# A change to a kernel

A Trainium2 kernel in raw Bass. Each change is traced through the code before it is run; then its result is given, and at the end why.

## The inputs

From the reference program:

~~~python
D_MODEL = 1024
BATCH = 1
SEQ = 512
DEPTH = 1
DEC_BATCH = 1
DEC_SEQ = 32
PAST_LEN = 1024
CHUNK = 64
Q_BLOCK = 128
ML_CHUNK = CHUNK
ML_HEADS = 4
ML_DK = 128
ML_DV = 128
SC_W = 512
CONV_W = 3
DA_HEADS = 4
DA_DQK = 64
DA_DV = 2 * DA_DQK
BR_W = 512
N_BRANCH = 3
D_FF = 2816
EPS = 1e-6
SPLIT_SIZES = (ML_HEADS * ML_DK, ML_HEADS * ML_DK, ML_HEADS * ML_DV, ML_HEADS * ML_DV, ML_HEADS, ML_HEADS,
               SC_W, SC_W, SC_W,
               DA_HEADS * 2 * DA_DQK, DA_HEADS * 2 * DA_DQK, DA_HEADS * DA_DV,
               N_BRANCH * D_MODEL)
IN_WIDTH = sum(SPLIT_SIZES)
kernel_name = "hybrid_mlstm_shortconv_diffattn_stream_step"
_drawn_inputs = setup_inputs
def setup_inputs(seed: int = 0) -> dict:
    key = jax.random.key(seed)
    ks = jax.random.split(key, 24)
    nrm = jax.random.normal
    f = jnp.float32
    return {
        "x_prompt": nrm(ks[0], (BATCH, SEQ, D_MODEL), f),
        "x_sample": nrm(ks[1], (DEC_BATCH, DEC_SEQ, D_MODEL), f),
        "cache_k": nrm(ks[2], (DEPTH, DEC_BATCH, PAST_LEN, DA_HEADS, 2 * DA_DQK), f),
        "cache_v": nrm(ks[3], (DEPTH, DEC_BATCH, PAST_LEN, DA_HEADS, DA_DV), f),
        "state_C": 0.1 * nrm(ks[4], (DEPTH, DEC_BATCH, ML_HEADS, ML_DK, ML_DV), f),
        "state_n": 0.1 * nrm(ks[5], (DEPTH, DEC_BATCH, ML_HEADS, ML_DK), f),
        "state_m": 0.5 * nrm(ks[6], (DEPTH, DEC_BATCH, ML_HEADS), f),
        "state_conv": nrm(ks[7], (DEPTH, DEC_BATCH, CONV_W - 1, SC_W), f),
        "state_ffn": nrm(ks[8], (DEPTH, DEC_BATCH, CONV_W - 1, 2 * D_FF), f),
        "norm1": 1.0 + 0.02 * nrm(ks[9], (DEPTH, D_MODEL), f),
        "w_in": nrm(ks[10], (DEPTH, D_MODEL, IN_WIDTH), f) * D_MODEL ** -0.5,
        "b_if": jnp.stack([0.1 * nrm(ks[11], (DEPTH, ML_HEADS), f),
                           3.0 + 0.1 * nrm(ks[12], (DEPTH, ML_HEADS), f)], axis=1),
        "ml_norm": 1.0 + 0.02 * nrm(ks[13], (DEPTH, ML_HEADS, ML_DV), f),
        "w_sc_conv": nrm(ks[14], (DEPTH, CONV_W, SC_W), f) * CONV_W ** -0.5,
        "da_lambda": 0.1 * nrm(ks[15], (DEPTH, 4, DA_DQK), f),
        "da_norm": 1.0 + 0.02 * nrm(ks[16], (DEPTH, DA_DV), f),
        "w_branch": nrm(ks[17], (DEPTH, N_BRANCH, BR_W, D_MODEL), f) * BR_W ** -0.5,
        "w_out": nrm(ks[18], (DEPTH, D_MODEL, D_MODEL), f) * D_MODEL ** -0.5,
        "norm2": 1.0 + 0.02 * nrm(ks[19], (DEPTH, D_MODEL), f),
        "w_up": nrm(ks[20], (DEPTH, D_MODEL, 2 * D_FF), f) * D_MODEL ** -0.5,
        "w_fconv": nrm(ks[21], (DEPTH, CONV_W, 2 * D_FF), f) * CONV_W ** -0.5,
        "w_down": nrm(ks[22], (DEPTH, D_FF, D_MODEL), f) * D_FF ** -0.5,
        "norm_f": 1.0 + 0.02 * nrm(ks[23], (D_MODEL,), f),
    }
def setup_inputs(seed=0):
    import zlib
    import numpy as np
    out = dict(_drawn_inputs(seed))
    spreads = {}
    factors = {'state_n': 3.988,
     'state_m': 3.271,
     'ml_norm': 8.0,
     'da_norm': 7.165,
     'norm2': 2.753,
     'norm_f': 2.909}
    for name, (base, spread) in spreads.items():
        noise = np.random.default_rng([zlib.crc32(name.encode()), seed]).standard_normal(out[name].shape)
        drawn = base * np.exp(spread * noise) if base else spread * noise
        out[name] = __import__('jax').numpy.asarray(drawn.astype(out[name].dtype))
    for name, factor in factors.items():
        out[name] = (out[name] * factor).astype(out[name].dtype)
    return out
~~~

## The kernel

This version passes the check below. Parts that the changes do not touch are left out, as marked.

~~~python
import concourse.bass as bass
from concourse import mybir
from contextlib import ExitStack
F32 = mybir.dt.float32
F32R = mybir.dt.float32r
ALU = mybir.AluOpType
ACT = mybir.ActivationFunctionType
AX = mybir.AxisListType
P = 128
DM = 1024
KD = DM // P
TP, TS, PAST = 512, 32, 1024
S0 = TP + 4
T = S0 + TS
HALF = T // 2
TILES = [(0, P), (P, P), (2 * P, P), (3 * P, P), (S0, TS)]
H = 4
BW = 512
DFF = 2816
JF = DFF // P
JU = 2 * JF
EPS = 1e-6
LAM_INIT = 0.2
NEG = -1e30
NRAW, NSPLIT = 2, 3
GROUP = KD * P
W_IN_AT = dict(mq=0, mk=512, mv=1024, mo=1536, sb=2056, sc=2568, sx=3080, dq=3592, dk=4104, dv=4616)
GATES_AT, BRANCH_AT = 2048, 5128
ML_ORDER = (4, 0, 1, 2, 3)
def streaming_encoder_step(nc, x_prompt, x_sample, cache_k, cache_v, state_C, state_n, state_m, state_conv,
# ... lines 31 to 35 left out
    def add(kind, *a):
        block_of[(kind, *a)] = len(block_of)
        ORDER.append((kind, a, block_of[(kind, *a)]))
    def unit(kind, *a):
        ORDER.append((kind, a, None))
# ... lines 41 to 78 left out
    fill = [("mo", 3)] + [(s, 0, j) for j in range(KD) for s in ("gt", "pr")]
# ... lines 80 to 111 left out
    BY_DVE = {"small", "xT", "tok", "gtr", "sx", "sb", "pr", "wo", "up", "dn", "state"}
    drained, count = {}, {"act": 0, "dve": 0}
    for kind, a, n in ORDER:
# ... lines 115 to 121 left out
        if kind in W_IN_AT or kind == "wo":
# ... lines 123 to 133 left out
    for kind, a, n in ORDER:
# ... lines 135 to 146 left out
    AHEAD = NSPLIT - 1
    tmp_slot, tmp_before, tmp_done, holder = {}, {}, {}, [None, None]
    def tmp_user(key, sem_name, value, slot=None):
        slot = (len(tmp_slot)) % 2 if slot is None else slot
        tmp_slot[key], tmp_before[key], tmp_done[key] = slot, holder[slot], (sem_name, value)
        holder[slot] = (sem_name, value)
    n_yl = 0
    for kind, a, n in ORDER:
        if kind in ("wo", "dn"):
# ... lines 156 to 159 left out
        elif kind in ("mo", "sb"):
# ... lines 161 to 171 left out
    with ctx:
        def sem(name):
            return ctx.enter_context(nc.semaphore(name))
        def up32(n):
            return (n + 31) // 32 * 32
        top = [up32(nc.sbuf_base)]
        def place(name, shape, at=None, dt=F32):
            size = 4
            for n in shape[1:]:
                size *= n
            here = top[0] if at is None else at
            if at is None:
                top[0] += up32(size)
                assert top[0] <= nc.sbuf_top, top[0] - nc.sbuf_top
            return nc.alloc_sbuf_tensor_at(name, shape, dt, offset=here)
        def span(floats):
            at = top[0]
            top[0] += up32(4 * floats)
            return at
        D = ctx.enter_context(nc.psum_tensor("D", [P, 4, 512], F32))
        X = ctx.enter_context(nc.psum_tensor("X", [P, 4, 512], F32))
        raw = place("raw", [P, NRAW, 2 * GROUP])
        w_h = place("w_h", [P, NSPLIT, GROUP], dt=F32R)
        w_l = place("w_l", [P, NSPLIT, GROUP], dt=F32R)
        xT = place("xT", [P, KD, T])
        H_AT = span(2 * KD * T)
        h_h = place("h_h", [P, KD, T], H_AT, F32R)
        h_l = place("h_l", [P, KD, T], H_AT + 4 * KD * T, F32R)
        tmp = place("tmp", [P, 2, T])
        ident = place("ident", [P, P])
        mean_w = place("mean_w", [P, P])
        causal = place("causal", [P, P])
        vec = place("vec", [P, 49])
        hist = place("hist", [P, 2, JU])
        fcw = place("fcw", [P, 3, JU])
        conv_last = place("conv_last", [P, 2, 2, 4])
        b_i, b_f, m_s = place("b_i", [H, 1]), place("b_f", [H, 1]), place("m_s", [H, 1])
        neg_lam = place("neg_lam", [P, 1])
        lam_e = place("lam_e", [P, 2])
        m_half = place("m_half", [P, 1])
        eps = place("eps", [P, 1])
# ... lines 213 to 222 left out
        M_AT, G_AT, K_AT = span(KD * T), span(KD * T), span(7360)
        Q_AT, DQ_AT, DK_AT, DV_AT, WORK_AT = span(4 * T), span(4 * T), span(4 * T), span(2560), span(2564)
        assert top[0] <= nc.sbuf_top, top[0] - nc.sbuf_top
        END_AT = top[0]
# ... lines 227 to 231 left out
        x_t = place("x_t", [P, 4, DM], K_AT)
        x_s = place("x_s", [TS, DM], G_AT)
        diag = place("diag", [P, 5, P], DK_AT + up32(4 * T))
        hn_x = place("hn_x", [P, 4, T], Q_AT)
        ssum = {1: place("ssum1", [P, T], DK_AT), 2: place("ssum2", [P, T], H_AT)}
        rstd = [place("rstd0", [P, T], DK_AT)[:], tmp[:, 1, :],
                place("rstd2", [P, T], H_AT + up32(4 * T))[:]]
        f_tmp = place("f_tmp", [P, 2, T], M_AT)
        k_out = place("k_out", [P, 5, 512], M_AT + 8 * T)
        sel = place("sel", [H, H, P], M_AT + 8 * T + 4 * 2560)
        rows_t = place("rows", [H, 8, T], G_AT)
        row = {nm: rows_t[:, i, :] for i, nm in enumerate(("lf", "ig", "cum", "m", "u", "g", "inter", "em"))}
        mkT = place("mkT", [P, 4, T], K_AT)
        mk_tok = place("mk_tok", [P, 5, H, P], K_AT + 16 * T)
        mv_tok = place("mv_tok", [P, 5, H, P + 1], K_AT + 16 * T + 4 * 2560)
        ml_junk = tmp[:, 0, :]
        mqT = place("mqT", [P, 4, T], Q_AT)
        dqT = place("dqT", [P, 4, T], DQ_AT)
        dkT = place("dkT", [P, 4, T], DK_AT)
# ... lines 251 to 266 left out
        A_AT = K_AT + up32(8 * (T + 2)) + 16 * T
# ... lines 268 to 280 left out
        FF_AT = M_AT + 8 * JF * T
        ups = place("ups", [P, 2, T + 2], FF_AT)
        acc = place("acc", [P, 2, 2, T], FF_AT + up32(8 * (T + 2)))
        ffn_last = place("ffn_last", [P, 2, 2, JU], FF_AT + up32(8 * (T + 2)) + 16 * T)
        assert FF_AT + up32(8 * (T + 2)) + 16 * T + 16 * JU <= END_AT
        Y_AT = H_AT + 2 * up32(4 * T)
        fst = place("fst", [P, 2, P], Y_AT)
        cst = place("cst", [16, P], Y_AT + 1024)
        yst = place("yst", [P, 4, DM], Y_AT + 1536)
        yst_s = place("yst_s", [TS, DM], Y_AT + 1536 + 16 * DM)
        assert Y_AT + 1536 + 20 * DM <= H_AT + 8 * KD * T
        sems = {}
        for nm in ("norm_mm sq_x rs_x diag_ready late_in acc_ready dense_done act_drained dve_drained small_in xs_in const_ready sq_done "
                   "sq_added rstd_ready rows_act rows_dve ml_scores ml_w ml_qi ml_pt ml_kw ml_num ml_c ml_rd ml_ssq "
                   "ml_rr ml_hn ml_ht ml_hm hl_dve hl_pool hn_dve hh_act wh_ready wl_ready part_used ck_in cv_in y_v y_h y_split yc_split "
                   "merged_v merged_h merged_split silu_done gh_ready gl_ready conv_done ck_tr ck_dve ck_act at_s at_mx at_exp at_wd at_tr at_wt at_o at_sq at_rr "
                   "at_on at_ot at_yc th_ready u_ready conv_kept merged_added hist_ready g_ready "
                   "lam_dve lam_act state_out y_out y_ready dve_chain act_chain pool_chain cst_ready yc_spare out_k out_v out_m out_C").split():
            sems[nm] = sem(nm)
        x_in = [sem(f"x_in{c}") for c in range(4)]
        raw_in = [sem(f"raw_in{i}") for i in range(NRAW)]
        S = sems
        def wait_drained(eng, n):
            e, v = drained[n]
            eng.wait_ge(S[e + "_drained"], v)
        def wait_tmp_free(eng, key):
            if tmp_before[key]:
                name, v = tmp_before[key]
                eng.wait_ge(S[name], v)
        def tmp_of(key):
            return tmp[:, tmp_slot[key], :]
        def dbuf(n):
            return D[:, 2 * (n % 2):2 * (n % 2) + 2, 0:HALF]
        def two(ap):
            return ap.rearrange("p (a b) -> p a b", a=2)
        def src_tok(name, j):
            return {"mk": mkT[:, j, :], "mv": f_tmp[:, j % 2, :], "dk": dkT[:, j, :], "dv": f_tmp[:, j % 2, :]}[name]
        def raw_view(g):
            item, k0, m, c0 = GROUPS[g]
            slot = raw[:, ITEMS.index(item) % NRAW, :]
            if item[0] == "if":
                return slot[:, 0:KD * 2 * H].rearrange("p (k f) -> p k f", k=KD)
            width = {"pr": 512, "dn": P}.get(item[0], 256)
            kc = {"pr": 4, "dn": 11}.get(item[0], KD)
            return slot[:, 0:kc * width].rearrange("p (k f) -> p k f", k=kc)[:, k0:k0 + m, c0:c0 + P]
        def split_view(w, g):
            m, f = GROUPS[g][2], 36 if GROUPS[g][0][0] == "if" else P
            return w[:, g % NSPLIT, 0:m * f].rearrange("p (k f) -> p k f", k=m)
        def wait_raw(eng, g):
            i = ITEMS.index(GROUPS[g][0])
            eng.wait_ge(raw_in[i % NRAW], 16 * (i // NRAW + 1))
        def wait_split_slot(eng, g):
            if g >= NSPLIT:
                name, v = group_used[g - NSPLIT]
                eng.wait_ge(S[name], v)
        def splits(n):
            return range(first_group[n] + AHEAD, first_group.get(n + 1, len(GROUPS)) + AHEAD)
        block = ctx.enter_context(nc.Block())
        @block.sync
        def _(sp):
            for c in range(4):
                sp.dma_start(x_t[:, c, :], x_prompt[0, P * c:P * c + P, :]).then_inc(x_in[c], 16)
            def small(dst, src):
                sp.dma_start(dst, src).then_inc(S["small_in"], 16)
            blocks = lambda ap: ap.rearrange("(j f) -> j f", f=P)
            for i, item in enumerate(ITEMS):
# ... lines 347 to 393 left out
            sp.wait_ge(S["state_out"], 64)
        @block.gpsimd
        def _(pool):
            g = nc.gpsimd
            chain = [0]
            def link(ins):
                chain[0] += 1
                ins.then_inc(S["pool_chain"], 1)
                pool.wait_ge(S["pool_chain"], chain[0])
            link(g.memset(ident[:], 0.0))
            g.affine_select(out=ident[:], in_=ident[:], compare_op=ALU.not_equal, fill=1.0, base=0,
                            pattern=[[-1, P]], channel_multiplier=1).then_inc(S["const_ready"], 1)
            g.memset(mean_w[:], 1.0 / DM).then_inc(S["const_ready"], 1)
            g.memset(xT[:, :, TP:S0], 0.0).then_inc(S["const_ready"], 1)
            link(g.memset(causal[:], 0.0))
            g.affine_select(out=causal[:], in_=causal[:], compare_op=ALU.is_ge, fill=NEG, base=0,
                            pattern=[[1, P]], channel_multiplier=-1).then_inc(S["const_ready"], 1)
            g.memset(eps[:], EPS).then_inc(S["const_ready"], 1)
            g.memset(m_half[:], -0.5).then_inc(S["const_ready"], 1)
            g.memset(C_p[:], 0.0).then_inc(S["const_ready"], 1)
            link(g.memset(sel[0:H], 0.0))
            g.affine_select(out=sel[0:H], in_=sel[0:H], compare_op=ALU.not_equal, fill=1.0, base=0,
                            pattern=[[-1, H], [0, P]], channel_multiplier=1).then_inc(S["const_ready"], 1)
            def rstd_small(x, scale, out, done):
                link(g.tensor_scalar(x, x, 1.0 / P, EPS, ALU.mult, ALU.add))
                link(g.tensor_tensor(x, x, m_half[0:x.shape[0], 0:1].to_broadcast(list(x.shape)), ALU.pow))
                g.tensor_tensor(out, x, scale, ALU.mult).then_inc(S[done], 1)
            def low_g(j):
                pool.wait_ge(S["gh_ready"], j + 1)
                g.tensor_tensor(g_l[:, j, :], acc[:, 0, j % 2, :], g_h[:, j, :].bitcast(F32), ALU.subtract)\
                    .then_inc(S["gl_ready"], 1)
            for kind, a, n in ORDER:
                if kind == "xT":
                    c, L = a[0], TILES[a[0]][1]
                    pool.wait_ge(S["sq_x"], c + 1)
                    s = ssx[0:L, c:c + 1]
                    link(g.tensor_scalar(s, s, 1.0 / DM, EPS, ALU.mult, ALU.add))
                    g.tensor_tensor(s, s, m_half[0:L, 0:1], ALU.pow).then_inc(S["rs_x"], 1)
                elif kind in ("wo", "dn"):
                    r = {"wo": 1, "dn": 2}[kind]
                    done = KD * (r - 1) + a[0]
                    pool.wait_ge(S["sq_done"], done + 1)
                    if a[0] == 0:
                        g.tensor_copy(ssum[r][:], tmp_of(("sq", r, 0))).then_inc(S["sq_added"], 1)
# ... lines 438 to 443 left out
                elif kind == "ml" and a[0] == 0:
                    u, c = a[1], ML_ORDER[a[1]]
                    L = TILES[c][1]
                    pool.wait_ge(S["ml_w"], u + 1)
                    if u >= 1:
                        pool.wait_ge(S["ml_num"], u)
                    wait_drained(pool, block_of[("tok", ("mk", 3))])
                    g.tensor_tensor(kw[0:L], mk_tok[0:L, c], w_ml[0:L, :, L - 1:L].to_broadcast([L, H, P]),
                                    ALU.mult).then_inc(S["ml_kw"], 1)
                elif kind == "ml" and a[0] == 1:
                    u, c = a[1], ML_ORDER[a[1]]
                    L = TILES[c][1]
                    pool.wait_ge(S["ml_ssq"], u + 1)
                    rstd_small(ssq[0:L, :], rden[0:L, :], rr[0:L, :], "ml_rr")
                    if c >= 3:
                        pool.wait_ge(S["ml_c"], u + 1)
                        Cn, oC, on_ = (C_p, p_C, p_n) if c == 3 else (C_s, s_C, s_n)
                        pool.dma_start(oC[0, 0].rearrange("h d e -> d h e"), Cn[:, :, 0:P]).then_inc(S["out_C"], 16)
                        pool.dma_start(on_[0, 0].rearrange("h d -> d h").unsqueeze(2), Cn[:, :, P:P + 1],
                                       allow_slow_non_contiguous=True)\
                            .then_inc(S["out_C"], 16)
                elif kind == "tok" and a[0] in (("dk", 3), ("dv", 3)):
                    wait_drained(pool, n)
                    tok, op, os, so = (k_out, p_k, s_k, "out_k") if a[0][0] == "dk" else \
                        (dv_tok[:].rearrange("p c h d -> p c (h d)"), p_v, s_v, "out_v")
                    pool.dma_start(op[0, 0].rearrange("(c p) h d -> p c (h d)", p=P), tok[:, 0:4, :])\
                        .then_inc(S[so], 16)
                    pool.dma_start(os[0, 0].rearrange("t h d -> t (h d)"), tok[0:TS, 4, :]).then_inc(S[so], 16)
                elif kind == "gtr":
                    pool.wait_ge(S["rows_dve"], 6)
                    pool.dma_start(p_m[0, 0].unsqueeze(1), row["m"][:, TP - 1:TP],
                                   allow_slow_non_contiguous=True).then_inc(S["out_m"], 16)
                    pool.dma_start(s_m[0, 0].unsqueeze(1), row["m"][:, T - 1:T],
                                   allow_slow_non_contiguous=True).then_inc(S["out_m"], 16)
                elif kind == "sx":
                    j = a[0]
                    pool.wait_ge(S["u_ready"], j + 1)
                    g.tensor_copy(conv_last[:, 0, :, j], u_c[:, j % 2, TP:TP + 2])
                    g.tensor_copy(conv_last[:, 1, :, j], u_c[:, j % 2, T:T + 2]).then_inc(S["conv_kept"], 1)
# ... lines 483 to 497 left out
                elif kind == "at" and a[0] == 3:
# ... lines 499 to 507 left out
                    link(g.tensor_copy(yh, src))
                    g.tensor_tensor(yl, src, yh.bitcast(F32), ALU.subtract).then_inc(S["yc_split"], 1)
                elif kind == "at" and a[0] == 0 and a[1] == 1:
                    for y in (yc_h, yc_l):
                        last = g.memset(y[:, :, TP:S0].bitcast(F32), 0.0)
                    last.then_inc(S["yc_spare"], 1)
                elif kind == "norm" and a[0] == 0:
                    for j in range(1, KD, 2):
                        pool.wait_ge(S["hh_act"], j + 1)
                        g.tensor_tensor(h_l[:, j, :], hn_x[:, j % 4, :], h_h[:, j, :].bitcast(F32), ALU.subtract)\
                            .then_inc(S["hl_pool"], 1)
                    g.memset(mv_tok[:, :, :, P:P + 1], 1.0).then_inc(S["const_ready"], 1)
                elif kind == "up":
                    j, part = a
# ... lines 522 to 543 left out
        def _(act):
            sc = nc.scalar
            chain = [0]
            def link(ins):
                chain[0] += 1
                ins.then_inc(S["act_chain"], 1)
                act.wait_ge(S["act_chain"], chain[0])
            act.dma_start(x_s[0:TS, :], x_sample[0]).then_inc(S["xs_in"], 16)
            for c, (_, L) in enumerate(TILES):
                act.wait_ge(x_in[c] if c < 4 else S["xs_in"], 16)
                if c >= 1:
                    act.wait_ge(S["sq_x"], c)
                sc.activation(tmp[0:L].rearrange("p a b -> p (a b)")[:, 0:DM], (x_t[:, c, :] if c < 4 else x_s[0:TS, :]),
                              ACT.Square, accum_out=ssx[0:L, c:c + 1]).then_inc(S["sq_x"], 1)
            def late(dst, src):
                act.dma_start(dst, src, allow_slow_non_contiguous=True).then_inc(S["late_in"], 16)
            late(b_i[:], b_if[0, 0].unsqueeze(1))
            late(b_f[:], b_if[0, 1].unsqueeze(1))
# ... lines 562 to 565 left out
            def split(g):
                wait_raw(act, g)
                wait_split_slot(act, g)
                src, dst = raw_view(g), split_view(w_h, g)
                if GROUPS[g][0][0] == "if":
                    sc.activation(dst[:, :, 0:H], src[:, :, 0:H], ACT.Copy)
                    sc.activation(dst[:, :, 32:36], src[:, :, H:2 * H], ACT.Copy).then_inc(S["wh_ready"], 1)
                else:
                    sc.activation(dst, src, ACT.Copy).then_inc(S["wh_ready"], 1)
            def high_g(j):
                act.wait_ge(S["g_ready"], j + 1)
                sc.activation(g_h[:, j, :], acc[:, 0, j % 2, :], ACT.Copy).then_inc(S["gh_ready"], 1)
            for g in range(AHEAD):
                split(g)
            def square_block(r, j, n):
                wait_drained(act, n)
                wait_tmp_free(act, ("sq", r, j))
                sc.activation(tmp_of(("sq", r, j)), xT[:, j, :], ACT.Square).then_inc(S["sq_done"], 1)
            for kind, a, n in ORDER:
# ... lines 585 to 756 left out
                elif kind == "up":
# ... lines 758 to 763 left out
                    sc.activation(acc[:, part, j % 2, :], ups[:, m % 2, 2:T + 2], ACT.Copy, scale=fcw[:, 2, jj:jj + 1])\
                        .then_inc(S["acc_ready"], 1)
                    if part == 1:
                        act.wait_ge(S["conv_done"], up_index[(j, 0)] + 1)
# ... lines 768 to 774 left out
                elif kind == "yT":
                    j = a[0]
                    act.wait_ge(S["dense_done"], n + 1)
                    b = 2 * (n % 2)
                    sc.activation(yst[:, :, P * j:P * j + P], D[:, b, :].rearrange("p (c f) -> p c f", c=4), ACT.Copy)
                    sc.activation(yst_s[0:TS, P * j:P * j + P], D[0:TS, b + 1, 0:P], ACT.Copy)\
                        .then_inc(S["act_drained"], 1)
        @block.vector
        def _(dve):
            v = nc.vector
            chain = [0]
            def link(ins):
                chain[0] += 1
                ins.then_inc(S["dve_chain"], 1)
                dve.wait_ge(S["dve_chain"], chain[0])
            def split(g):
# ... lines 791 to 793 left out
                if GROUPS[g][0][0] == "if":
# ... lines 795 to 798 left out
                    v.tensor_tensor(lo[:, :, 32:36], src[:, :, H:2 * H], hi[:, :, 32:36].bitcast(F32),
                                    ALU.subtract).then_inc(S["wl_ready"], 1)
                else:
                    dve.wait_ge(S["wh_ready"], g + 1)
                    v.tensor_tensor(lo, src, hi.bitcast(F32), ALU.subtract).then_inc(S["wl_ready"], 1)
            def combine(u, p0, p1):
                s = psum_p[:, u % 2, :]
                dve.wait_ge(S["at_exp"], u + 2)
                if u == 0:
                    dve.wait_ge(S["lam_dve"], 3)
                link(v.reciprocal(rsum[:, u % 4, :], s))
                link(v.scalar_tensor_tensor(out=kap[:], in0=s[:, 0:1], scalar=rsum[:, u % 4, 1:2], in1=neg_lam[:],
                                            op0=ALU.mult, op1=ALU.mult))
                v.scalar_tensor_tensor(out=p0, in0=p1, scalar=kap[:], in1=p0, op0=ALU.mult, op1=ALU.add)\
                    .then_inc(S["at_wd"], 1)
            for kind, a, n in ORDER:
# ... lines 815 to 819 left out
                if kind == "small":
                    v.memset(rstd[0][:, TP:S0], 0.0)
                    dve.wait_ge(S["dense_done"], n + 1)
                    link(v.tensor_copy(vec[:], D[:, b, 0:49]))
                    link(v.tensor_scalar(vec[:, 44:48], vec[:, 44:48], 0.5, None, ALU.mult))
                    link(v.tensor_scalar(vec[:, 48:49], vec[:, 48:49], 1.0 - LAM_INIT, None, ALU.mult))
                    v.tensor_copy(hist[:].rearrange("p a b -> p (a b)"), D[:, b, 49:49 + 2 * JU])
                    v.tensor_copy(fcw[:].rearrange("p a b -> p (a b)"), D[:, b + 1, 0:3 * JU])\
                        .then_inc(S["dve_drained"], 1)
                elif kind == "lam":
                    dve.wait_ge(S["late_in"], 6 * 16)
                    link(v.tensor_tensor(lam_p[:], lam_t[:, :, 0, :], lam_t[:, :, 1, :], ALU.mult))
                    v.reduce_sum(lam_e[:], lam_p[:], axis=AX.X).then_inc(S["lam_dve"], 2)
                    dve.wait_ge(S["lam_act"], 1)
                    link(v.tensor_scalar(neg_lam[:], lam_e[:, 1:2], -LAM_INIT, None, ALU.add))
                    v.tensor_tensor(neg_lam[:], neg_lam[:], lam_e[:, 0:1], ALU.subtract).then_inc(S["lam_dve"], 1)
                elif kind == "xT":
                    dve.wait_ge(S["dense_done"], n + 1)
                    c, (col, L) = a[0], TILES[a[0]]
                    v.tensor_copy(xT[:, :, col:col + L].rearrange("p (a j) t -> p a j t", a=2),
                                  D[:, b:b + 2, :].rearrange("p a (j t) -> p a j t", j=4)[:, :, :, 0:L])\
                        .then_inc(S["dve_drained"], 1)
                    dve.wait_ge(S["rs_x"], c + 1)
                    v.tensor_scalar(diag[0:L, c, 0:L], ident[0:L, 0:L], ssx[0:L, c:c + 1], None, ALU.mult)\
                        .then_inc(S["diag_ready"], 1)
                elif kind == "rstd":
                    for g in range(AHEAD):
# ... lines 847 to 849 left out
                    def low(j):
                        dve.wait_ge(S["hh_act"], j + 1)
                        v.tensor_tensor(h_l[:, j, :], hn_x[:, j % 4, :], h_h[:, j, :].bitcast(F32), ALU.subtract)\
                            .then_inc(S["hl_dve"], 1)
# ... lines 854 to 861 left out
                elif kind == "norm" and a[0] == 2:
                    wait_drained(dve, n)
                    for j in range(KD):
                        v.scalar_tensor_tensor(out=xT[:, j, :], in0=xT[:, j, :],
                                               scalar=vec[:, 2 * KD + j:2 * KD + j + 1],
                                               in1=rstd[2], op0=ALU.mult, op1=ALU.mult).then_inc(S["y_ready"], 1)
                elif kind == "if":
                    wait_drained(dve, n)
                    v.tensor_scalar(row["lf"], row["lf"], b_f[:], None, ALU.add).then_inc(S["rows_dve"], 1)
                    link(v.memset(row["em"], 1.0))
                    for col, _ in TILES:
                        last = v.memset(row["em"][:, col:col + 1], 0.0)
                    last.then_inc(S["rows_dve"], 1)
                elif kind == "rows" and a[0] == 1:
                    dve.wait_ge(S["rows_act"], 1)
                    dve.wait_ge(S["rows_dve"], 2)
                    v.scalar_tensor_tensor(out=row["lf"], in0=row["lf"], scalar=0.0, in1=row["g"], op0=ALU.min,
                                           op1=ALU.subtract).then_inc(S["rows_dve"], 1)
                    dve.wait_ge(S["rows_dve"], 3)
                    v.tensor_tensor_scan(row["cum"], row["em"], row["lf"], 0.0, ALU.mult, ALU.add)
                    v.memset(row["m"][:, TP:S0], 0.0)
                    v.tensor_tensor_scan(row["m"][:, 0:TP], row["lf"][:, 0:TP], row["ig"][:, 0:TP], 0.0,
                                         ALU.add, ALU.max).then_inc(S["rows_dve"], 2)
                    v.tensor_tensor_scan(row["m"][:, S0:T], row["lf"][:, S0:T], row["ig"][:, S0:T], m_s[:],
                                         ALU.add, ALU.max).then_inc(S["rows_dve"], 1)
                    dve.wait_ge(S["rows_dve"], 6)
                    v.tensor_tensor(row["g"], row["ig"], row["cum"], ALU.subtract)
                    v.tensor_tensor(row["u"], row["cum"], row["m"], ALU.subtract).then_inc(S["rows_dve"], 1)
                elif kind == "tok":
                    name, j = a[0]
                    dve.wait_ge(S["dense_done"], n + 1)
                    if name == "dv" or name == "mv":
                        dst = (mv_tok if name == "mv" else dv_tok)[:, :, j, 0:P]
                    elif name == "mk":
                        dst = mk_tok[:, :, j, :]
                    else:
                        dst = k_out[:, :, P * j:P * j + P]
                    v.tensor_copy(dst[:, 0:4, :], D[:, b, :].rearrange("p (c f) -> p c f", c=4))
                    v.tensor_copy(dst[0:TS, 4, :], D[0:TS, b + 1, 0:P]).then_inc(S["dve_drained"], 1)
                elif kind == "gtr":
                    dve.wait_ge(S["dense_done"], n + 1)
                    for t, s in ((gT, 0), (emT, 1)):
                        v.tensor_copy(t[:, 0:4, :], D[:, b + s, 0:16].rearrange("p (c h) -> p c h", c=4))
                        last = v.tensor_copy(t[0:TS, 4, :], D[0:TS, b + s, 16:20])
                    last.then_inc(S["dve_drained"], 1)
                elif kind == "ml":
                    stage, u = a
                    c = ML_ORDER[u]
                    col, L = TILES[c]
                    C = C_p if c < 4 else C_s
                    if stage == 0:
                        dve.wait_ge(S["ml_scores"], u + 1)
                        if u >= 1:
                            dve.wait_ge(S["ml_ht"], u)
                        inter = X[:, 2, :].rearrange("p (h t) -> p h t", h=H)
                        v.tensor_tensor(qi[:, :, 0:L], mqT[:, :, col:col + L], inter[:, :, 0:L], ALU.mult)
                        v.tensor_copy(il[:], inter[:, :, L - 1]).then_inc(S["ml_qi"], 1)
                        dve.wait_ge(S["ml_w"], u + 1)
                        scores = X[:, 1, :].rearrange("p (h t) -> p h t", h=H)
# ... lines 921 to 946 left out
                elif kind == "sample":
                    c = a[0]
                    dve.wait_ge(S["at_s"], c + 1)
                    v.tensor_reduce(nmax[:, 0, c:c + 1], X[:].rearrange("p a b -> p (a b)")[:, 0:1056], AX.X, ALU.max,
                                    negate=True).then_inc(S["at_mx"], 1)
                    if c == 1:
                        combine(0, prob[:, 0, :], prob[:, 1, :])
# ... lines 954 to 973 left out
                elif kind == "sx":
                    j = a[0]
                    dve.wait_ge(S["dense_done"], n + 1)
                    wait_drained(dve, block_of[("sc", j)])
                    u = u_c[:, j % 2, :]
# ... lines 979 to 981 left out
                    v.tensor_tensor(two(u[:, 2:T + 2]), dbuf(n), two(scb[:, j, :]), ALU.mult)\
                        .then_inc(S["dve_drained"], 1)
                    wait_drained(dve, n)
                    link(v.tensor_copy(u[:, S0:S0 + 2], vec[:, 36:44].rearrange("p (r j) -> p r j", r=2)[:, :, j]))
# ... lines 986 to 992 left out
                elif kind == "sb":
                    dve.wait_ge(S["dense_done"], n + 1)
                    wait_tmp_free(dve, ("sb", a[0]))
                    v.tensor_tensor(two(tmp_of(("sb", a[0]))), dbuf(n), two(scb[:, a[0], :]), ALU.mult)\
                        .then_inc(S["dve_drained"], 1)
                elif kind == "pr":
                    br, j = a
# ... lines 1000 to 1061 left out
        def _(pe):
            t = nc.tensor
            def product(n, x_h, x_l, wait_k=None):
                gs, kx = range(first_group[n], first_group[n + 1]), 0
                kall = sum(GROUPS[g][2] for g in gs)
                for g in gs:
# ... lines 1068 to 1070 left out
                    for k in range(GROUPS[g][2]):
# ... lines 1072 to 1078 left out
                        kx += 1
                    last.then_inc(S["dense_done" if g == gs[-1] else "part_used"], 1)
            def wait_h(r):
                def wait(k):
                    if r == 0:
                        pe.wait_ge(S[("hl_dve", "hl_pool")[k % 2]], k // 2 + 1)
                    else:
                        if k == KD - 2:
                            pe.wait_ge(S["sq_added"], KD)
                            mean_square(1, X, 0).then_inc(S["norm_mm"], 1)
                        pe.wait_ge(S["hl_dve"], KD // 2 + k + 1)
                return wait
            def mean_square(r, out, b):
                for half in range(2):
                    last = t.matmul(out[:, b + half, 0:HALF], mean_w[:], ssum[r][:, HALF * half:HALF * half + HALF],
                                    start=True, stop=True)
                return last
            for kind, a, n in ORDER:
# ... lines 1097 to 1099 left out
                if kind == "small":
                    pe.wait_ge(S["small_in"], 10 * 16)
                    t.transpose(D[:, b, 0:49], small_a[0:49, :], ident[0:49, 0:49])
                    t.transpose(D[:, b, 49:49 + 2 * JU], small_b[0:2 * JU, :], ident[0:2 * JU, 0:2 * JU])
                    t.transpose(D[:, b + 1, 0:66], small_c[0:66, 0, :], ident[0:66, 0:66])
                    t.transpose(D[:, b + 1, 66:132], small_c[0:66, 1, :], ident[0:66, 0:66])\
                        .then_inc(S["dense_done"], 1)
                elif kind == "xT":
                    c, L = a[0], TILES[a[0]][1]
                    if c == 0:
                        pe.wait_ge(S["const_ready"], 8)
                    pe.wait_ge(x_in[c] if c < 4 else S["xs_in"], 16)
                    src = x_t[:, c, :] if c < 4 else x_s[0:TS, :]
                    for j in range(KD):
                        last = t.transpose(D[:, b + j // 4, P * (j % 4):P * (j % 4) + L], src[:, P * j:P * j + P],
                                           ident[0:L, 0:L])
                    last.then_inc(S["dense_done"], 1)
                elif kind == "rstd":
                    for c, (_, L) in enumerate(TILES):
                        pe.wait_ge(S["diag_ready"], c + 1)
                        last = t.matmul(D[:, b + c // 4, P * (c % 4):P * (c % 4) + L], mean_w[0:L, :],
                                        diag[0:L, c, 0:L], start=True, stop=True)
                    last.then_inc(S["dense_done"], 1)
                elif kind == "norm":
                    if n is not None:
                        pe.wait_ge(S["sq_added"], 2 * KD)
                        mean_square(2, D, b).then_inc(S["dense_done"], 1)
                elif kind == "if":
                    product(n, h_h, h_l, wait_h(0))
# ... lines 1129 to 1145 left out
                elif kind == "tok":
# ... lines 1147 to 1149 left out
                    for c in range(4):
                        t.transpose(D[:, b, P * c:P * c + P], src[:, P * c:P * c + P], ident[:])
                    t.transpose(D[0:TS, b + 1, 0:P], src[:, S0:T], ident[:]).then_inc(S["dense_done"], 1)
                elif kind == "gtr":
                    pe.wait_ge(S["rows_act"], 2)
                    for s, nm in enumerate(("g", "em")):
                        for c, (col, L) in enumerate(TILES):
                            last = t.transpose(D[0:L, b + s, H * c:H * c + H], row[nm][:, col:col + L], ident[0:H, 0:H])
                    last.then_inc(S["dense_done"], 1)
                elif kind == "ml":
                    stage, u = a
                    c = ML_ORDER[u]
                    col, L = TILES[c]
                    C = C_p if c < 4 else C_s
                    hs = range(H)
                    if stage == 0:
                        if u == 0:
                            wait_drained(pe, block_of[("mq", 3)])
                        else:
                            pe.wait_ge(S["ml_c"], u)
                        lw = X[0:L, 0, :].rearrange("p (h t) -> p h t", h=H)[:, :, 0:L]
                        t.matmul(lw, ident[0:L, 0:L], causal[0:L, 0:L].unsqueeze(1).to_broadcast([L, H, L]),
                                 start=True, stop=False, skip_group_check=True)
                        for h in hs:
                            t.matmul(X[0:L, 0, P * h:P * h + L], sel[0:H, h, 0:L], row["u"][:, col:col + L],
                                     start=False, stop=h == H - 1, skip_group_check=True)
                        for h in hs:
                            t.matmul(X[0:L, 1, P * h:P * h + L], mkT[:, h, col:col + L], mqT[:, h, col:col + L],
                                     start=True, stop=True)
                        for h in hs:
                            last = t.matmul(X[:, 2, P * h:P * h + L], sel[0:H, h, :], row["inter"][:, col:col + L],
                                            start=True, stop=True)
                        last.then_inc(S["ml_scores"], 1)
                    elif stage == 1:
                        if u >= 1:
                            pe.wait_ge(S["ml_hm"], u)
                        pe.wait_ge(S["ml_pt"], u + 1)
                        pe.wait_ge(S["ml_qi"], u + 1)
                        pe.wait_ge(S["ml_kw"], u + 1)
                        if u == 0:
                            wait_drained(pe, block_of[("tok", ("mv", 3))])
                            pe.wait_ge(S["const_ready"], 9)
                        for h in hs:
                            o = X[0:L, h // 2, 129 * (h % 2):129 * (h % 2) + 129]
# ... lines 1194 to 1235 left out
                elif kind == "at":
                    stage, u = a
                    h, i = (u - 1) // 4, (u - 1) % 4
                    nk = P * (i + 1)
                    if stage == 0:
                        pe.wait_ge(S["at_exp"], u + 1)
                        if u == 1:
                            pe.wait_ge(S["at_wt"], 1)
                        for c in range(2):
                            d = slice(64 * c, 64 * c + 64)
                            t.matmul(X[:, c, 0:nk], dqT[d, h, P * i:P * i + P], dkT[d, h, 0:nk],
                                     start=True, stop=False, skip_group_check=True)
                            last = t.matmul(X[:, c, nk - 64:nk], causal[64:65, :], mean_w[64:65, 0:64], start=False,
                                            stop=True, skip_group_check=True)
                        last.then_inc(S["at_s"], 1)
                    elif stage == 1:
                        pe.wait_ge(S["at_wd"], u + 1)
                        if u == 0:
                            for kb in range(8):
                                t.transpose(X[:, kb // 4, P * (kb % 4):P * (kb % 4) + P], prob[:, 0, P * kb:P * kb + P],
                                            ident[:])
                            last = t.transpose(X[0:TS, 2, 0:P], prob[:, 0, PAST:PAST + TS], ident[:])
# ... lines 1258 to 1282 left out
                    else:
                        pe.wait_ge(S["at_on"], u + 1)
                        pe.wait_ge(S["at_wt"], min(u + 2, 17) if u else 1)
                        t.transpose(X[:, 2, 0:P], on[:, u % 2, :], ident[:]).then_inc(S["at_ot"], 1)
                elif kind == "state":
                    pe.wait_ge(S["hist_ready"], JU)
# ... lines 1289 to 1291 left out
                    t.transpose(D[0:16, b + 1, 0:P], conv_last[:].rearrange("p s r j -> p (s r j)"), ident[:])\
                        .then_inc(S["dense_done"], 1)
                elif kind == "yT":
                    j = a[0]
                    pe.wait_ge(S["y_ready"], j + 1)
                    for c in range(4):
                        t.transpose(D[:, b, P * c:P * c + P], xT[:, j, P * c:P * c + P], ident[:])
                    t.transpose(D[0:TS, b + 1, 0:P], xT[:, j, S0:T], ident[:]).then_inc(S["dense_done"], 1)
_INS = ["x_prompt", "x_sample", "cache_k", "cache_v", "state_C", "state_n", "state_m", "state_conv", "state_ffn",
        "norm1", "w_in", "b_if", "ml_norm", "w_sc_conv", "da_lambda", "da_norm", "w_branch", "w_out", "norm2",
        "w_up", "w_fconv", "w_down", "norm_f"]
_OUTS = [(1, TP, DM), (1, TS, DM),
# ... lines 1304 to 1307 left out
def kernel(**inputs):
# ... lines 1309 to 1313 left out
    for name in _INS:
        a = _np.ascontiguousarray(inputs[name])
        arrays[f"in_{name}"] = a
        args.append(nc.dram_tensor(f"in_{name}", a.shape, mybir.dt.from_np(a.dtype), kind="ExternalInput").ap())
    for i, shape in enumerate(_OUTS):
        args.append(nc.dram_tensor(f"out_{i}", shape, F32, kind="ExternalOutput").ap())
# ... lines 1320 to 1323 left out
~~~

## The check

Each version is built for the chip and then run in the instruction-level simulator with its race detector on. The run must end, and the outputs must be finite and agree with the reference within bounds. A version can fail by a data race, a semaphore race, a deadlock, NaN or inf, wrong values, a read of memory that it has not written, or a refusal by the build. The simulator fills memory that was never written with NaN and refuses most reads of bytes that still belong to an earlier tile. The race detector takes semaphore waits and drains, with what follows from them, as order. Queue order serves between TensorE's matmuls and transposes, except in the row-tile case below; on another engine it does not order a compute instruction's write after an earlier compute instruction's read, whatever the distance. It also counts as data races, when nothing orders them, two engines on one PSUM bank and 32-partition quadrant, reads included; two matmuls from different row tiles of one tiling mode into one bank and quadrant; and two Pool instructions in which different Q7 cores both read or both write the same 16 partitions, the cores being counted from each operand's start partition. A wait on an engine's compute instruction covers its earlier compute instructions. Most reads of SBUF or PSUM bytes last written under another tensor's name are refused, padding included.

## Change 1, to the kernel above

~~~diff
--- before.py
+++ after.py
@@ -197,10 +197,13 @@
         H_AT = span(2 * KD * T)
         h_h = place("h_h", [P, KD, T], H_AT, F32R)
         h_l = place("h_l", [P, KD, T], H_AT + 4 * KD * T, F32R)
+        TMP_AT = top[0]
         tmp = place("tmp", [P, 2, T])
-        ident = place("ident", [P, P])
-        mean_w = place("mean_w", [P, P])
-        causal = place("causal", [P, P])
+        ident_r = place("ident", [P, P], dt=F32R)
+        mean_r = place("mean_w", [P, P], dt=F32R)
+        causal = place("causal", [P, P], dt=F32R)
+        ident, mean_w = ident_r[:].bitcast(F32), mean_r[:].bitcast(F32)
+        sel = place("sel", [36, H])
         vec = place("vec", [P, 49])
         hist = place("hist", [P, 2, JU])
         fcw = place("fcw", [P, 3, JU])
@@ -238,7 +241,9 @@
                 place("rstd2", [P, T], H_AT + up32(4 * T))[:]]
         f_tmp = place("f_tmp", [P, 2, T], M_AT)
         k_out = place("k_out", [P, 5, 512], M_AT + 8 * T)
-        sel = place("sel", [H, H, P], M_AT + 8 * T + 4 * 2560)
+        ui = place("ui", [36, 2, T], G_AT, F32R)
+        bd_u = place("bd_u", [36, H, P], M_AT + 8 * T + 4 * 2560, F32R)
+        bd_i = place("bd_i", [36, H, P], TMP_AT + up32(4 * T), F32R)
         rows_t = place("rows", [H, 8, T], G_AT)
         row = {nm: rows_t[:, i, :] for i, nm in enumerate(("lf", "ig", "cum", "m", "u", "g", "inter", "em"))}
         mkT = place("mkT", [P, 4, T], K_AT)
@@ -290,7 +295,7 @@
         yst_s = place("yst_s", [TS, DM], Y_AT + 1536 + 16 * DM)
         assert Y_AT + 1536 + 20 * DM <= H_AT + 8 * KD * T
         sems = {}
-        for nm in ("norm_mm sq_x rs_x diag_ready late_in acc_ready dense_done act_drained dve_drained small_in xs_in const_ready sq_done "
+        for nm in ("ui_ready bd_ready norm_mm sq_x rs_x diag_ready late_in acc_ready dense_done act_drained dve_drained small_in xs_in const_ready sq_done "
                    "sq_added rstd_ready rows_act rows_dve ml_scores ml_w ml_qi ml_pt ml_kw ml_num ml_c ml_rd ml_ssq "
                    "ml_rr ml_hn ml_ht ml_hm hl_dve hl_pool hn_dve hh_act wh_ready wl_ready part_used ck_in cv_in y_v y_h y_split yc_split "
                    "merged_v merged_h merged_split silu_done gh_ready gl_ready conv_done ck_tr ck_dve ck_act at_s at_mx at_exp at_wd at_tr at_wt at_o at_sq at_rr "
@@ -400,20 +405,29 @@
                 chain[0] += 1
                 ins.then_inc(S["pool_chain"], 1)
                 pool.wait_ge(S["pool_chain"], chain[0])
-            link(g.memset(ident[:], 0.0))
-            g.affine_select(out=ident[:], in_=ident[:], compare_op=ALU.not_equal, fill=1.0, base=0,
+            link(g.memset(ident, 0.0))
+            g.affine_select(out=ident_r[:], in_=ident_r[:], compare_op=ALU.not_equal, fill=1.0, base=0,
                             pattern=[[-1, P]], channel_multiplier=1).then_inc(S["const_ready"], 1)
-            g.memset(mean_w[:], 1.0 / DM).then_inc(S["const_ready"], 1)
+            g.memset(mean_w, 1.0 / DM).then_inc(S["const_ready"], 1)
             g.memset(xT[:, :, TP:S0], 0.0).then_inc(S["const_ready"], 1)
-            link(g.memset(causal[:], 0.0))
+            link(g.memset(causal[:].bitcast(F32), 0.0))
             g.affine_select(out=causal[:], in_=causal[:], compare_op=ALU.is_ge, fill=NEG, base=0,
                             pattern=[[1, P]], channel_multiplier=-1).then_inc(S["const_ready"], 1)
             g.memset(eps[:], EPS).then_inc(S["const_ready"], 1)
             g.memset(m_half[:], -0.5).then_inc(S["const_ready"], 1)
             g.memset(C_p[:], 0.0).then_inc(S["const_ready"], 1)
-            link(g.memset(sel[0:H], 0.0))
-            g.affine_select(out=sel[0:H], in_=sel[0:H], compare_op=ALU.not_equal, fill=1.0, base=0,
-                            pattern=[[-1, H], [0, P]], channel_multiplier=1).then_inc(S["const_ready"], 1)
+            link(g.memset(sel[:], 0.0))
+            g.affine_select(out=sel[0:H], in_=sel[0:H], compare_op=ALU.not_equal, fill=float(DM), base=0,
+                            pattern=[[-1, H]], channel_multiplier=1).then_inc(S["const_ready"], 1)
+            def block_diagonal(u):
+                col, L = TILES[ML_ORDER[u]]
+                if u >= 1:
+                    pool.wait_ge(S["ml_scores"], u)
+                for i, out in enumerate((bd_u, bd_i)):
+                    last = g.tensor_tensor(out[:, :, 0:L],
+                                           ui[:, i, col:col + L].bitcast(F32).unsqueeze(1).to_broadcast([36, H, L]),
+                                           sel[:].unsqueeze(2).to_broadcast([36, H, L]), ALU.mult)
+                last.then_inc(S["bd_ready"], 1)
             def rstd_small(x, scale, out, done):
                 link(g.tensor_scalar(x, x, 1.0 / P, EPS, ALU.mult, ALU.add))
                 link(g.tensor_tensor(x, x, m_half[0:x.shape[0], 0:1].to_broadcast(list(x.shape)), ALU.pow))
@@ -453,6 +467,8 @@
                 elif kind == "ml" and a[0] == 1:
                     u, c = a[1], ML_ORDER[a[1]]
                     L = TILES[c][1]
+                    if u < 4:
+                        block_diagonal(u + 1)
                     pool.wait_ge(S["ml_ssq"], u + 1)
                     rstd_small(ssq[0:L, :], rden[0:L, :], rr[0:L, :], "ml_rr")
                     if c >= 3:
@@ -470,6 +486,8 @@
                         .then_inc(S[so], 16)
                     pool.dma_start(os[0, 0].rearrange("t h d -> t (h d)"), tok[0:TS, 4, :]).then_inc(S[so], 16)
                 elif kind == "gtr":
+                    pool.wait_ge(S["ui_ready"], 1)
+                    block_diagonal(0)
                     pool.wait_ge(S["rows_dve"], 6)
                     pool.dma_start(p_m[0, 0].unsqueeze(1), row["m"][:, TP - 1:TP],
                                    allow_slow_non_contiguous=True).then_inc(S["out_m"], 16)
@@ -887,6 +905,16 @@
                     dve.wait_ge(S["rows_dve"], 6)
                     v.tensor_tensor(row["g"], row["ig"], row["cum"], ALU.subtract)
                     v.tensor_tensor(row["u"], row["cum"], row["m"], ALU.subtract).then_inc(S["rows_dve"], 1)
+                    dve.wait_ge(S["rows_dve"], 7)
+                    v.memset(ui[:].bitcast(F32), 0.0)
+                elif kind == "rows" and a[0] == 2:
+                    dve.wait_ge(S["rows_act"], 2)
+                    v.tensor_copy(sel[32:36], sel[0:H])
+                    v.tensor_copy(ui[0:H, 0, :], row["u"])
+                    link(v.tensor_copy(ui[0:H, 1, :], row["inter"]))
+                    for i, nm in enumerate(("u", "inter")):
+                        last = v.tensor_tensor(ui[32:36, i, :], row[nm], ui[0:H, i, :].bitcast(F32), ALU.subtract)
+                    last.then_inc(S["ui_ready"], 1)
                 elif kind == "tok":
                     name, j = a[0]
                     dve.wait_ge(S["dense_done"], n + 1)
@@ -1167,19 +1195,17 @@
                             wait_drained(pe, block_of[("mq", 3)])
                         else:
                             pe.wait_ge(S["ml_c"], u)
-                        lw = X[0:L, 0, :].rearrange("p (h t) -> p h t", h=H)[:, :, 0:L]
-                        t.matmul(lw, ident[0:L, 0:L], causal[0:L, 0:L].unsqueeze(1).to_broadcast([L, H, L]),
+                        pe.wait_ge(S["bd_ready"], u + 1)
+                        lw, inter = (X[:, i, :].rearrange("p (h t) -> p h t", h=H)[:, :, 0:L] for i in (0, 2))
+                        t.matmul(lw[0:L], ident_r[0:L, 0:L], causal[0:L, 0:L].unsqueeze(1).to_broadcast([L, H, L]),
                                  start=True, stop=False, skip_group_check=True)
-                        for h in hs:
-                            t.matmul(X[0:L, 0, P * h:P * h + L], sel[0:H, h, 0:L], row["u"][:, col:col + L],
-                                     start=False, stop=h == H - 1, skip_group_check=True)
+                        t.matmul(lw[0:L], mean_r[0:36, 0:L], bd_u[:, :, 0:L], start=False, stop=True,
+                                 skip_group_check=True)
                         for h in hs:
                             t.matmul(X[0:L, 1, P * h:P * h + L], mkT[:, h, col:col + L], mqT[:, h, col:col + L],
                                      start=True, stop=True)
-                        for h in hs:
-                            last = t.matmul(X[:, 2, P * h:P * h + L], sel[0:H, h, :], row["inter"][:, col:col + L],
-                                            start=True, stop=True)
-                        last.then_inc(S["ml_scores"], 1)
+                        t.matmul(inter, mean_r[0:36, :], bd_i[:, :, 0:L], start=True, stop=True)\
+                            .then_inc(S["ml_scores"], 1)
                     elif stage == 1:
                         if u >= 1:
                             pe.wait_ge(S["ml_hm"], u)
@@ -1245,7 +1271,7 @@
                             d = slice(64 * c, 64 * c + 64)
                             t.matmul(X[:, c, 0:nk], dqT[d, h, P * i:P * i + P], dkT[d, h, 0:nk],
                                      start=True, stop=False, skip_group_check=True)
-                            last = t.matmul(X[:, c, nk - 64:nk], causal[64:65, :], mean_w[64:65, 0:64], start=False,
+                            last = t.matmul(X[:, c, nk - 64:nk], causal[64:65, :], mean_r[64:65, 0:64], start=False,
                                             stop=True, skip_group_check=True)
                         last.then_inc(S["at_s"], 1)
                     elif stage == 1:
~~~

### Trace

1. Hunks in order.
   - Allocation: `TMP_AT`; `ident`, `mean_w` and `causal` become F32R tensors, the first two with F32 views; new `sel` [36, 4].
   - Overlays: old `sel` is dropped; `ui` goes at G_AT, `bd_u` at the old `sel` address, `bd_i` inside `tmp`.
   - Semaphores: `ui_ready`, `bd_ready`.
   - Pool: constants through bitcasts, new `sel` fill, `block_diagonal`; calls at `ml` stage 1 and at `gtr`.
   - DVE: memset of `ui` at the end of `rows` 1; new `rows` 2 branch.
   - PE: `ml` stage 0 uses one matmul for u (X bank 0) and one for inter (X bank 2); the attention mask uses `mean_r`.

2. Views. `ident` and `mean_w` are now access patterns, so `ident[:]`, `ident[0:L, 0:L]` and `mean_w[0:L, :]` still slice. The F32R operands are paired: `ident_r` with `causal`, `mean_r` with `bd_u` and `bd_i`, and `causal[64:65, :]` with `mean_r[64:65, 0:64]`. `mean_r` is written by an F32 memset only, as is `yc_h`'s gap. Its value 1/1024 is a power of two, so no rounding is involved. Unprinted uses of `causal` cannot be checked.

3. Constant count. The increments are ident 1, mean 2, xT 3, causal 4, eps 5, m_half 6, C_p 7, sel 8; the ninth is still `mv_tok`. PE's waits for 8 and 9 keep their meaning.

4. Space. T = 548. The only new span is `sel`, 16 bytes rounded to 32; left-out allocations prevent a total. `bd_u` starts at M_AT + 4384 + 10240 = 14624 and ends at 16672, under the region's 17536. `k_out` ends exactly at 14624. `bd_i` starts at up32(2192) = 2208 and ends at 4256, under `tmp`'s 4384. It clears slot 0, hence `ml_junk`, which ends at 2192.

5. Does `ui` destroy live rows? It covers bytes 0..4383 of G_AT, which are `lf` and `ig` on partitions 0..3. `m` (6576..8767), `u`, `g`, `inter` and `em` lie higher. The last printed readers are the scans and `row["g"]`. `dve.wait_ge(S["rows_dve"], 7)` waits for the `u` instruction and so covers them. `rows_act` 1 precedes the ACT result they use. ACT's second rows pass is left out; the printed data flow gives it u and m rather than lf or ig.

6. Earlier `x_s` at the same bytes: PE's transposes reach DVE through `dense_done`, ACT's Square through `sq_x`, then `rs_x`. The memset covers all 36 partitions under the name `ui`, so partitions 4..31 are zero and no old-name byte is read.

7. Is the memset ordered before the copies into `ui`? The memset carries no increment, and `rows_act` 2 need not follow from it. This is a same-engine write after write. `v.tensor_copy(sel[32:36], sel[0:H])` runs between memset and first `ui` copy. The Trainium skill's Vector page states that a DVE op normally does not start until the previous one's pipeline empties, and warns that this is no visibility fence for an adjacent dependent read; one intervening DVE op removed that staleness. The overlap here is not adjacent and reads nothing. The check denies queue order explicitly for a write after a read, which this is not. The passing code does guard adjacent rewrites (`link(v.memset(row["em"], 1.0))`), so some risk stays open.

8. `rows` 2 operands. The copy from partitions 0..3 to 32..35 has legal starts. `link` on the second `ui` copy covers the first before the subtraction reads both. The subtraction's inputs both start at partition 0, so no quadrant mismatch arises. `ui_ready` on the last covers `sel` too. `sel`'s memset and fill reach DVE by const_ready 8, PE and dense_done. A `("rows", 2)` entry in ORDER is left out; PE's wait for `rows_act` 2 implies a second ACT pass, but the name is not printed.

9. `block_diagonal`, first trip: Pool at `gtr` waits `ui_ready` 1 and writes [36, 4, 32] into both outputs; `bd_ready` becomes 1. PE at u = 0 waits 1. All operands start at partition 0, so the cores agree. PE reads columns 0:32 only, all written.

10. Middle trip: Pool at stage 1, u = 1 calls `block_diagonal(2)`, waits `ml_scores` 2 and then overwrites. That increment sits on unit 1's inter matmul, after the matmul that read `bd_u`; PE completes matmuls in order. The wait also orders Pool's own rewrite, since PE waited for `bd_ready` 2. Last: u = 3 writes unit 4 after `ml_scores` 4; `bd_ready` ends at 5, which PE waits for.

11. Could this deadlock? If stage 0 of unit u+1 came before stage 1 of u in ORDER, Pool would wait for `ml_w` u+2 before making the matrix. But PE's stage 0 already waits `ml_c` for the previous unit, whose numerators and state follow stage 1. So stage 1 comes first, and no cycle appears. `gtr` on Pool waits for `ui_ready`, and DVE's `rows` 2 work behind it waits for `rows_act` 2, which PE's `gtr` already needs.

12. Does `bd_i` meet a `tmp` user? Slot 1 must be unused from `gtr` until PE's unit 4 scores. `sq` users come later, with `wo`. The slots and ORDER places of `mo` and `sb` are left out and cannot be decided. The one printed fill list puts `mo` 3 with 16 other items, 17 in all, the number of attention units. Later users following PE inherit order behind its reads.

13. Values. Each column h of `bd_u` holds 1024·hi in partition h and 1024·lo in partition 32+h; times 1/1024 over 36 rows gives hi + lo. Zero rows add zero. Split u keeps its accuracy. The mask remains about -1e30 after rounding, and about -1e27 in attention, so exp still gives zero.

14. PSUM. The u matmul writes the same [L, 4, L] columns as the mask's start, with `start=False`; bits are set there. Four 128-column heads make 512 fp32, one bank. Inter fills the same columns of bank 2 that DVE's view reads. Both operands start at row 0, so no second row tile position appears.

15. Weighing. No printed line shows a certain fault. The riskiest new accesses are the unsignalled `ui` memset before its copies, separated by the `sel` copy, and `bd_i` in `tmp` slot 1, whose other users are partly unprinted. Reuse of `bd_u` and `bd_i` is closed by `pool.wait_ge(S["ml_scores"], u)`. A pass is forecast, with a data race the likeliest failure.

Verdict before the run: it passes the check (chance of passing: 64 in 100).

### Result

The version read memory that it had not written, or went out of bounds.

~~~text
RuntimeError: Attempt to read data for sbuf tensor rows_103 (id: 60) accessed memory that's partially uninitialized
~~~

## Trying a fix

The message says that a read through `rows` met bytes that were never written in part of its range; it names no row and no columns. `ui` now takes whole rows: `v.tensor_copy(ui[0:H, 1, :], row["inter"])` reads all T = 548 columns, and so does the second subtraction. The scores matmuls read `row["inter"][:, col:col + L]` only, so columns 512 to 515, between TP and S0, were never needed. Row u is written whole by `row["cum"]` minus `row["m"]`, whose gap has its own memset. No printed line writes `inter`; the left-out ACT pass likely fills it tile by tile and skips the gap. A repair that keeps the whole-row copy has to define those four columns before it, with a completed write. One memset in `rows` 1 serves both whole-row readers, without splitting three instructions by column.

~~~diff
--- before.py
+++ after.py
@@ -908,4 +908,5 @@
                     dve.wait_ge(S["rows_dve"], 7)
                     v.memset(ui[:].bitcast(F32), 0.0)
+                    link(v.memset(row["inter"][:, TP:S0], 0.0))
                 elif kind == "rows" and a[0] == 2:
                     dve.wait_ge(S["rows_act"], 2)
~~~

The memset gives columns 512 to 515 of `inter` a zero, and `link` completes it before the copies; that wait also covers the earlier `ui` memset. `dve_chain` is counted as instructions are emitted, so no other count moves, and no space is added. If ACT writes `inter` by tile, its bytes are disjoint; if it writes the whole row, the new line would race. The use of `tmp` slot 1 by `bd_i`, partly unprinted, remains the main risk. A pass is more likely than not. Chance of passing: 70 in 100.

The patched version passed the check.

The run confirms that the four gap columns were the unwritten bytes; the left-out ACT writer remains a guess, and the version was not run on a chip. The patch cures the fault for the check and gives up no part of the change. "three instructions" is wrong: two printed instructions read `inter`. Whether `link` was needed was not tested alone; it also waits for the `ui` memset. No second place shows.

## Why change 1 failed

The rule is the check's: a copy's or a subtraction's read of memory never written is refused, whether or not its value is used later. Before the change the column slices of the removed matmuls kept the gap unread, since `TILES` leaves it out. `block_diagonal` slices by tile too, so the gap never reaches `bd_u`, `bd_i` or an output.

On a chip. Only the checker objects to this; by the code and the pages no harm to the result on a chip follows (not run).

The trace in hindsight. No step asked whether `row["inter"]` was written over its full width. Step 8 treated the copies' start partitions and the `link`, and step 9 closed with "PE reads columns 0:32 only, all written", which speaks of the block matrices, not of the source row. The hint was printed: `m` needs its own gap memset. The ACT writes of `inter` are not printed, so the gap could be suspected but not proved.

Step 7 left the unsignalled `ui` memset open as a possible race. The patched version closes it: `link(v.memset(row["inter"][:, TP:S0], 0.0))` waits for an instruction after that memset, and such a wait covers earlier ones. Whether the failing version would have been refused there next was not tested. The other risk of step 15, `bd_i` in `tmp` slot 1, drew no refusal in the patched version. Step 15's ranking lacked the fault met first. The byte sums in step 4 and the semaphore counts in steps 3, 9 and 10 hold.

To carry over. When a change widens a read, as a full-width copy in place of per-tile reads does, check that every byte it now covers has a writer, spare columns between tiles included, even if nothing downstream uses them.
